# A change to a kernel

A Trainium2 kernel in raw Bass. Each change is traced through the code before it is run; then its result is given, and at the end why.

## The inputs

From the reference program:

~~~python
D_MODEL = 1024
BATCH = 1
SEQ = 256
DEPTH = 2
D_FF = 2816
NORM_EPS = 1e-6
NSA_HEADS = 8
NSA_KV_HEADS = 2
NSA_GROUP = NSA_HEADS // NSA_KV_HEADS
NSA_HEAD_DIM = 64
CMP_BLOCK = 32
CMP_STRIDE = 16
SEL_BLOCK = 64
SEL_TOPK = 16
WINDOW = 512
Q_BLOCK = 128
ROPE_THETA = 10000.0
FORCE_SCORE = 1e4
SSD_HEADS = 16
SSD_HEAD_DIM = 64
SSD_D_INNER = SSD_HEADS * SSD_HEAD_DIM
SSD_GROUPS = 2
SSD_STATE = 128
SSD_CONV = 4
SSD_CHUNK = 128
SSD_NORM_EPS = 1e-5
RWKV_HEAD_DIM = 64
RWKV_HEADS = D_MODEL // RWKV_HEAD_DIM
DECAY_LORA = 64
AAA_LORA = 64
GATE_LORA = 160
RWKV_GN_EPS = 64e-5
N_EVEN = (DEPTH + 1) // 2
N_ODD = DEPTH // 2
NSA_Q_W = NSA_HEADS * NSA_HEAD_DIM
NSA_KV_W = NSA_KV_HEADS * NSA_HEAD_DIM
SSD_XBC = SSD_D_INNER + 2 * SSD_GROUPS * SSD_STATE
IN_SPLITS = (NSA_Q_W, NSA_KV_W, NSA_KV_W, NSA_KV_W, NSA_KV_W, NSA_KV_W, NSA_KV_W,
             NSA_HEADS * 3, SSD_D_INNER, SSD_XBC, SSD_HEADS)
IN_WIDTH = sum(IN_SPLITS)
MIX_OUT_WIDTH = NSA_Q_W + SSD_D_INNER
def setup_inputs(seed=0):
    out = dict(first_inputs(seed))
    for name, value in second_inputs(seed + 1).items():
        if name != "x":
            out[name + "_2"] = value
    return out
def setup_inputs(seed=0):
    import zlib
    import numpy as np
    out = dict(_drawn_inputs(seed))
    spreads = {}
    factors = {'a_cmp_pe_k': 8.0,
     'a_cmp_pe_v': 8.0,
     'c_w1': 8.0,
     'c_w2': 8.0,
     'c_ln_b': 3.984,
     'norm_g_2': 6.185,
     'lam_q2_2': 8.0,
     'subln_g_2': 8.0,
     'final_g_2': 2.672}
    for name, (base, spread) in spreads.items():
        noise = np.random.default_rng([zlib.crc32(name.encode()), seed]).standard_normal(out[name].shape)
        drawn = base * np.exp(spread * noise) if base else spread * noise
        out[name] = __import__('jax').numpy.asarray(drawn.astype(out[name].dtype))
    for name, factor in factors.items():
        out[name] = (out[name] * factor).astype(out[name].dtype)
    return out
~~~

## The kernel

This version passes the check below. Parts that the changes do not touch are left out, as marked.

~~~python
import numpy as np
import concourse.bass as bass
from concourse import mybir
from contextlib import ExitStack
F32 = mybir.dt.float32
ALU = mybir.AluOpType
ACT = mybir.ActivationFunctionType
AX = mybir.AxisListType.X
P = 128
S = 256
T = S // P
D = 1024
KD = D // P
# ... lines 14 to 24 left out
SH = 16
# ... lines 26 to 39 left out
def constants():
# ... lines 41 to 62 left out
    tok = i[:, None, None] + P * np.arange(T)[None, :, None]
# ... lines 64 to 83 left out
        at = self.top if start is None else start
# ... lines 85 to 87 left out
def plan_weights(d):
    plan, at = [], {}
# ... lines 90 to 94 left out
        at[key] = len(plan)
# ... lines 96 to 100 left out
    for layer in range(2):
        ffn(("ffn", 2 * layer), d["ffn1_w_gate"][layer], d["ffn1_w_up"][layer], d["ffn1_w_down"][layer])
        if layer == 0:
# ... lines 104 to 113 left out
            plan.append([(P, (0, 256), (KD, 24), wk[:, :, GL0:GL0 + 24]), (P, (24, 256), (KD, 16), wk[:, :, DT0:DT0 + 16])])
            plan.append([((64 * i, 64 * i + 64), 0, (32, 64), d[n][0].rearrange("(l d) e -> d l e", d=64))
                         for i, n in enumerate(("a_cmp_w1_k", "a_cmp_w1_v"))])
            for c in range(6):
                plan.append([wide(w, XBC0 + 256 * c)])
            for c in range(4):
                plan.append([wide(w, Z0 + 256 * c)])
            at["mixer_out"] = len(plan)
            for c in range(6):
                plan.append([tall(d["ab_w_out"][0], 2 * c)])
        else:
            at["rwkv"] = len(plan)
            square = lambda n: [[wide(d[n][0], 256 * c)] for c in range(4)]
            k_part, r_part = square("c_w_k"), square("c_w_r")
            plan += k_part[:3]
            plan.append([(P, 0, (KD, 64), d["c_w1"][0].rearrange("(k p) n -> p k n", p=P)),
                         (P, 512, (KD, 64), d["c_a1"][0].rearrange("(k p) n -> p k n", p=P))])
            plan.append([(64, 0, (1, D), d["c_w2"][0].rearrange("p (o n) -> p o n", o=1)),
                         ((64, P), 0, (1, D), d["c_a2"][0].rearrange("p (o n) -> p o n", o=1))])
            plan.append(k_part[3])
# ... lines 134 to 141 stand in the diff
        ffn(("ffn", 2 * layer + 1), d["ffn2_w_gate"][layer], d["ffn2_w_up"][layer], d["ffn2_w_down"][layer])
    for layer in range(2):
        at[("hybrid", layer)] = len(plan)
        for c in (0, 2, 4, 1, None, 3, 5, 8, 10, 12, 9, 11, 13, 6, 7, 14, 15):
            plan.append([wide(d["w_in_2"][layer], 4096, 8) if c is None else wide(d["w_in_2"][layer], 256 * c)])
        at[("hybrid_out", layer)] = len(plan)
        for c in range(4):
            plan.append([tall(d["w_out_2"][layer], 2 * c)])
    return plan, at
def model_kernel(nc, d, out, stop=None):
    ctx = ExitStack()
    with ctx:
        def sb(name, shape):
# ... lines 155 to 158 left out
        x = sb("x", [P, T, D])
        xm = sb("xm", [META, D])
        hT = sb("hT", [P, KD, L2])
        gains = sb("gains", [P, 12, D])
# ... lines 163 to 165 left out
        small = sb("small", [P, 512])
        arena = sb("arena", [P, 18656])
        more = sb("more", [P, 2048])
        ps = ctx.enter_context(nc.psum_tensor("ps", [P, 8, 512], F32))
        def const(name, rows=P):
            o, n = CONST[name]
            return cst[0:rows, o:o + n]
        ident, ones = const("ident"), const("ones")
# ... lines 174 to 184 left out
        slot_used = sem("slot_used")
        stage_done = sem("stage_done")
        to_dve, dve_out = sem("to_dve"), sem("dve_out")
        to_act, act_out = sem("to_act"), sem("act_out")
# ... lines 189 to 194 left out
        plan, at = plan_weights(d)
# ... lines 196 to 203 left out
        def step_end(eng, turn):
            eng.drain().then_inc(stage_done, 1)
# ... lines 206 to 218 left out
        def group(o, pairs, frees=0):
            for i, (l, r) in enumerate(pairs):
                last = nc.tensor.matmul(o, l, r, start=(i == 0), stop=(i == len(pairs) - 1))
                if i == 0 and frees:
                    last.then_inc(slot_used, int(frees))
            return last
        def bank_d(n):
            return ps[:, (n - 1) % 4, :]
        def bank_a(n):
            return ps[:, 4 + (n - 1) % 4, :]
        def slot8(n, w=256):
            return ring[:, n % NSLOT, 0:KD * w].rearrange("p (k n) -> p k n", k=KD)
        def slot2(n):
            return ring[:, n % NSLOT, :].rearrange("p (c n) -> p c n", c=2)
        def take_slot(pe, n):
            pe.wait_ge(slot_in[n % NSLOT], slot_value[n])
        def load_slot(sp, n):
            if n >= NSLOT:
                sp.wait_ge(slot_used, n - NSLOT + 1)
# ... lines 238 to 287 left out
        def x_norm_act(act, t, first=False):
# ... lines 289 to 291 left out
            nc.scalar.activation(x_ss[:, t:t + 1], x_ss[:, t:t + 1], ACT.Sqrt, scale=1.0 / D, bias=eps1).then_inc(x_rooted, 1)
# ... lines 293 to 296 left out
        def meta_norm_act(act, new):
# ... lines 298 to 300 left out
            nc.scalar.activation(m_ss, m_ss, ACT.Sqrt, scale=1.0 / D, bias=eps1[0:META]).then_inc(m_rooted, 1)
# ... lines 302 to 331 left out
        def y_dve(dve, t, post, gain):
            z = xn[:, t, :]
            dve.wait_ge(y_done, dve_y())
            nc.vector.tensor_tensor(z[:, 512:1024], ps[:, 2 * t + 1, :], gains[:, gain, 512:1024], ALU.mult).then_inc(y_z, 1)
            y_bias_dve(dve, t, 0, post)
            nc.vector.tensor_tensor(z[:, 0:512], ps[:, 2 * t, :], gains[:, gain, 0:512], ALU.mult).then_inc(y_z, 1)
# ... lines 338 to 349 left out
        def hybrid_end_act(act, col):
            nc.scalar.preload_act_table(ACT.Sqrt)
            if col is None:
# ... lines 353 to 358 left out
                nc.scalar.activation(x_ss[:, 1:2], y_ss[:, 1:2], ACT.Sqrt, scale=1.0 / D, bias=y_bias[:, 0:1]).then_inc(x_rooted, 1)
# ... lines 360 to 379 left out
        def hybrid_final_dve(dve):
# ... lines 381 to 393 left out
            nc.vector.tensor_scalar(y_bias[:, 0:1], y_ss[:, 0:1], 1.0 / D, 1e-6, ALU.mult, ALU.add).then_inc(y_bias_in, 1)
# ... lines 395 to 397 left out
        def product_pe(pe, s0, nk, lag, lhs, meta=False, ready=lambda k: None, amid=lambda: None, final=False, ahead=0, banks=lambda: None):
            def rows(t, k, halves=(0, 1)):
# ... lines 400 to 411 left out
            for k in range(nk - lag):
# ... lines 413 to 417 left out
                if k % 2 == 1:
                    m.then_inc(slot_used, 1)
            for t in tiles:
# ... lines 421 to 426 left out
                for k in range(nk - lag, nk):
# ... lines 428 to 434 left out
                    if t == T - 1 and k % 2 == 1 and k < nk - 1:
                        m.then_inc(slot_used, 1)
                m.then_inc(y_done, 1)
            pe.drain().then_inc(slot_used, 1)
# ... lines 439 to 461 left out
        def ffn_pe(pe, call, between):
# ... lines 463 to 469 left out
            def direct(t):
                for w in range(2):
                    take_slot(pe, s0 + w)
                    for i in range(2):
                        for k in range(KD):
                            m = nc.tensor.matmul(ps[:, 4 + w, 256 * i + P * t:256 * i + P * (t + 1)], slot8(s0 + w)[:, k, i * P:(i + 1) * P],
                                                 hT[:, k, h_cols(t)], start=(k == 0), stop=(k == KD - 1))
                            if t == 1 and w == 1 and i == 0 and k == 0:
                                m.then_inc(slot_used, 1)
                    if t == 1:
                        m.then_inc(gu_done, 1)
            def raw_first(q):
# ... lines 482 to 485 left out
                for w in range(2):
                    take_slot(pe, n + w)
                    first, m = product(gu_a[:, w, 0], w_part(n + w, 0, 0), h_part(0, 0))
                    if w == 0 and q > 1:
                        first.then_inc(slot_used, 1)
# ... lines 491 to 497 left out
            def mixed_first(q):
                n, u = s0 + 2 * q, 10 * call + q - 1
                gu_a, gu_b = gu_banks(q)
                for i, v in ((1, 0), (2, 1), (3, 2)):
                    pe.wait_ge(h_sums, 4 * call + i)
                    for w in range(2):
# ... lines 504 to 506 left out
                        if q == 1 and i == 1 and w == 0:
                            first.then_inc(slot_used, 1)
# ... lines 509 to 626 left out
        def ffn_dve(dve, call, post_col, gain, meta, b1=6, early=lambda dve, part: None):
# ... lines 628 to 670 left out
            g0, g1 = gains[:, gain, 0:512], gains[:, gain, 512:1024]
# ... lines 672 to 722 left out
        def rows(v):
# ... lines 724 to 879 left out
        def mixer_pe(pe):
# ... lines 881 to 898 left out
            def turn_d():
                n = pe_d()
                if n > 4:
                    pe.wait_ge(dve_out, n - 4)
                return bank_d(n)
# ... lines 904 to 938 left out
            for l in range(32):
                for hs in (slice(0, 64), slice(64, P)):
                    m = nc.tensor.matmul(ps[hs, 6, 0:30], w1[hs, l, :], blk[hs, l, :, :], start=(l == 0), stop=(l == 31),
                                         skip_group_check=True)
# ... lines 943 to 946 left out
            for p in range(STEPS):
# ... lines 948 to 1000 left out
                if 0 <= u < len(UNITS):
# ... lines 1002 to 1008 left out
                    rows, half = slice(32 * j, 32 * j + 32), slice((j % 2) * 64, (j % 2) * 64 + 64)
# ... lines 1010 to 1045 left out
        def x_job_pe(pe, job):
            kind = job[0]
            if kind == "norm":
# ... lines 1049 to 1053 left out
                group(ps[:, 6, 0:S], [(ones, zr[:, 4 * g + i, :]) for i in range(4)]).then_inc(nm_ready, 1)
# ... lines 1055 to 1090 left out
            else:
# ... lines 1092 to 1095 left out
                for hh in range(2):
                    h = 2 * i + hh
                    rows, hs = slice(64 * hh, 64 * hh + 64), slice(64 * h, 64 * h + 64)
                    nc.tensor.matmul(b[rows, 0:P], xd[0][:, hs], seg[:, (2 * q) % 4, h % 4, :], start=True, stop=True, skip_group_check=True)
                    nc.tensor.matmul(b[rows, P:S], xd[1][:, hs], seg[:, (2 * q + 1) % 4, h % 4, :], start=True, stop=False,
                                     skip_group_check=True)
# ... lines 1102 to 1210 left out
        def mixer_dve(dve):
            n0 = dve_u.n
            dve_u.n += len(UNITS)
            def next_d():
                n = dve_d()
                dve.wait_ge(to_dve, n)
                return bank_d(n)
            def rope(raw, tmp, rotated, cos, sin):
                nc.vector.tensor_tensor(tmp, rotated, sin, ALU.mult).then_inc(dve_out, 1)
                dlink(dve, nc.vector.tensor_tensor(raw, raw, cos, ALU.mult))
                dve.wait_ge(dve_out, dve_d.n)
# ... lines 1222 to 1307 left out
            for p in range(STEPS):
# ... lines 1309 to 1331 left out
                if p == 1:
                    nc.vector.tensor_copy(kcmp, next_d()[:, 0:30]).then_inc(dve_out, 1)
                    nc.vector.tensor_copy(vcmp[:, :, :], next_d()[:, 0:P].rearrange("p (g n) -> p g n", g=2)).then_inc(dve_out, 1)
# ... lines 1335 to 1339 left out
                if p == 2:
                    dve.wait_ge(m_zero, 2)
                    madd = const("cmpadd").rearrange("p (t o n) -> p t o n", t=T, o=1).broadcast_to([P, T, 4, NCMP])
                    for g in range(2):
                        m = nc.vector.tensor_tensor(pcmp[:, :, 4 * g:4 * g + 4, 0:NCMP],
                                                    next_d()[:, 0:8 * NCMP].rearrange("p (t h n) -> p t h n", t=T, h=4), madd, ALU.add)
                        m.then_inc(dve_out, 1)
                    dve.wait_ge(dve_out, dve_d.n)
# ... lines 1348 to 1365 left out
                if 0 <= u < len(UNITS):
                    t, j = UNITS[u]
                    n, half = n0 + u + 1, slice((j % 2) * 64, (j % 2) * 64 + 64)
                    dve.wait_ge(o_ready, n)
                    nc.vector.tensor_copy(mA[half].rearrange("p (g k) n -> p g k n", g=2)[:, :, j // 2, t * P:(t + 1) * P],
                                          ps[half, 6, 0:2 * P].rearrange("p (g n) -> p g n", g=2)).then_inc(o_taken, 1)
# ... lines 1372 to 1401 left out
            pool.wait_ge(m_zero, 2)
            nc.gpsimd.memset(cid[:, :, :].rearrange("p h n -> p (h n)"), 0.0).then_inc(m_zero, 1)
        def wide8(o):
            return arena[:, o:o + 2048].rearrange("p (k n) -> p k n", k=KD)
        def grow(i):
            return gains[:, i:i + 2, :].rearrange("p a (k n) -> p (a k) n", n=S)
        def bytok(a):
            return a.rearrange("p k n -> p (k n)").rearrange("p (t n) -> p t n", t=T)
        def flat(a):
            return a.rearrange("p k n -> p (k n)")
        wa = [wide8(2048 * i) for i in range(9)]
        w_xx, w_r, w_k, w_ep, w_a, w_rk = wa[0], wa[3], wa[4], wa[6], wa[7], wa[8]
        w_kk, w_c, w_em = grow(0), grow(2), grow(10)
# ... lines 1415 to 1428 stand in the diff
        hflat = hT[:, :, :].rearrange("p k n -> p (k n)")[:, 0:2048]
        at64 = hflat.rearrange("p (h n) -> p h n", h=32)
        at0 = more[0:32, 1024:2048].rearrange("p (h n) -> p h n", h=32)
        m32 = more[:, 1024:2048].rearrange("p (h n) -> p h n", h=32)
        t64 = flat(w_em).rearrange("p (h n) -> p h n", h=32)
        m64 = flat(w_c).rearrange("p (h n) -> p h n", h=32)
        tts = [flat(wa[1 + t]).rearrange("p (h n) -> p h n", h=SH) for t in range(T)]
        ry = hflat.rearrange("p (t n) -> p t n", t=T)
        btk, ktk = arena[:, 12288:13312], arena[:, 13312:14336]
        s0bd = gains[:, 10, :].rearrange("p (j n) -> p j n", j=KD)
        gA = [(arena[:, 768 * b:768 * (b + 1)] if b < 2 else gains[:, 2:4, :].rearrange("p a n -> p (a n)")[:, 768 * (b - 2):768 * (b - 1)])
              .rearrange("p (h w n) -> p h w n", h=2, w=3) for b in range(4)]
        rhs_sb = [arena[:, 1536 + P * b:1536 + P * (b + 1)] for b in range(4)]
        u_sb = [gains[:, 3, 512 + P * b:512 + P * (b + 1)] for b in range(4)]
        yadd = [gains[:, 11, :], more[:, 0:1024]]
        yT = wa[4]
        bonus = small[:, 384:416].rearrange("p (t h) -> p t h", t=T)
        mid = small[:, 416:432].rearrange("p (k t) -> p k t", t=T)
        emid, eend = small[:, 432:440], small[:, 440:448]
# ... lines 1448 to 1458 left out
        job = {}
        def rwkv_pe(pe):
            s = at["rwkv"]
            def turn_a(*name):
                n = pe_a()
                if n > 4:
                    pe.wait_ge(act_out, n - 4)
                job[name] = n
                return n
            def turn_d(*name):
                n = pe_d()
                if n > 4:
                    pe.wait_ge(dve_out, n - 4)
                job[name] = n
                return n
            def norm_product(j):
                pe.wait_ge(act_out, job["k", j])
                n = turn_d("ss", j)
                group(bank_d(n)[:, 0:S], [(const("blockones"), w_c[:, j, :])]).then_inc(to_dve, 1)
            def pair_scores(p2):
                pe.wait_ge(ax_ready, 2 * p2 + 2)
                o = [bank_a(turn_a("x", p2, 0)), bank_d(turn_d("x", p2, 1)) if p2 == 3 else bank_a(turn_a("x", p2, 1))]
                for t in range(T):
                    tk = slice(t * P, (t + 1) * P)
                    for i in range(2):
                        for hh in range(2):
# ... lines 1485 to 1487 left out
                            if t == 1 and i == 1:
                                m.then_inc(to_dve if p2 == 3 and hh == 1 else to_act, 1)
# ... lines 1490 to 1493 left out
            for t in range(T):
                for c in range(KD):
                    pe.wait_ge(mix_ready, KD * t + c + 1)
                    for j in range(4):
                        m = nc.tensor.matmul(bank_a(first[j])[:, t * P:(t + 1) * P], slot8(s + j // 2)[:, c, (j % 2) * P:(j % 2 + 1) * P],
                                             (mix_0[:, c, :], MB[0][:, c, P:S])[t], start=(c == 0), stop=(c == KD - 1))
                        if t == 1 and c == KD - 1:
                            m.then_inc(to_act, 1)
# ... lines 1502 to 1504 left out
            def tile_product(name, j, slot, m_in, frees):
# ... lines 1506 to 1508 left out
                group(bank_a(n)[:, 0:S], [(slot8(slot)[:, c, (j % 2) * P:(j % 2 + 1) * P], m_in[:, c, :]) for c in range(KD)], frees)\
                    .then_inc(to_act, 1)
            def rate_product(j):
                n = [turn_a("sig", j, 0), turn_a("sig", j, 1)]
                for i in range(2):
                    nc.tensor.matmul(bank_a(n[i])[:, 0:S], ring[64 * i:64 * i + 64, S_W2 % NSLOT, j * P:(j + 1) * P],
                                     low[64 * i:64 * i + 64, :], start=True, stop=True).then_inc(to_act, 1)
# ... lines 1516 to 1523 left out
            for c in range(KD):
                for i in range(2):
# ... lines 1526 to 1528 left out
                    if c == 0 and i == 0:
                        m.then_inc(slot_used, 1)
            m.then_inc(to_act, 1)
# ... lines 1532 to 1534 left out
            pe.wait_ge(act_out, job["low",])
# ... lines 1536 to 1540 left out
            tile_product("k", 7, S_K3, MB[0], 0)
# ... lines 1542 to 1547 left out
            pe.wait_ge(mix_ready, 6 * KD)
            for j in range(4):
                r_product(j)
            pair_scores(0)
            r_product(4)
            pair_scores(1)
            r_product(5)
            pair_scores(2)
            r_product(6)
            pair_scores(3)
            r_product(7)
            take_slot(pe, S_G)
            pe.wait_ge(mix_ready, 7 * KD)
# ... lines 1561 to 1567 stand in the diff
                n = turn_a("v", c4)
                for t in range(T):
                    m = group(bank_a(n)[:, t * 256:(t + 1) * 256],
                              [(MB[4][:, c, t * P:(t + 1) * P], slot8(S_V + c4)[:, c, :]) for c in range(KD)], 1 - t)
                m.then_inc(to_act, 1)
            s = S_V + 4
            pe.wait_ge(sc_dve, 1)
            for t in range(T):
                n = turn_d("m32", t)
                for h in range(SH):
                    ch = SH * t + h
                    for g in range(2):
                        m = nc.tensor.matmul(bank_d(n)[64 * g + 32:64 * g + 64, 32 * h:32 * h + 32],
                                             at0[:, ch, :] if g == 0 else at64[64:96, ch, 32:64], t64[64 * g:64 * g + 32, ch, 0:32],
                                             start=True, stop=True, skip_group_check=True)
# ... lines 1583 to 1605 stand in the diff
                pe.wait_ge(dve_out, job["m32", t])
                n = turn_d("t32", t)
                for h in range(SH):
                    ch = SH * t + h
                    for g in range(2):
# ... lines 1611 to 1646 stand in the diff
                for j4 in range(2):
                    n = turn_a("yt", t, j4)
                    for j in range(4):
                        k = 4 * j4 + j
                        if k % 2 == 0:
                            pe.wait_ge(y_gn, 4 * t + k // 2 + 1)
                        m = nc.tensor.transpose(bank_a(n)[:, j * P:(j + 1) * P], ry[:, t, k * P:(k + 1) * P], ident)
                    m.then_inc(to_act, 1)
                if t == 0:
                    pe.wait_ge(dve_out, pe_d.n)
                for k in range(KD):
                    if k % 4 == 0:
                        pe.wait_ge(act_out, job["yt", t, k // 4])
# ... lines 1660 to 1663 left out
                    for h in range(2):
                        m = nc.tensor.matmul(ps[:, 2 * t + h, :], yT[:, k, t * P:(t + 1) * P], slot2(s + k // 2)[:, k % 2, h * 512:(h + 1) * 512],
# ... lines 1666 to 1668 left out
                    elif t == 1 and k % 2 == 1:
                        m.then_inc(slot_used, 1)
            pe.drain().then_inc(slot_used, 1)
        def chunk_pe(pe, t, turn_a, turn_d):
            tk = slice(t * P, (t + 1) * P)
            for i in range(KD + 3):
                if i < KD:
                    j = i
                    n = [turn_d("g", t, j, 0), turn_d("g", t, j, 1)]
                    for w, (l, r) in enumerate(((w_k, w_r), (w_k, w_kk), (w_a, w_r))):
                        for hh in range(2):
# ... lines 1680 to 1682 left out
                            if w == 2:
                                m.then_inc(to_dve, 1)
                if 1 <= i <= KD:
                    j = i - 1
                    pe.wait_ge(dve_out, job["g", t, j, 1])
                    n = turn_a("rhs", t, j)
                    if t == 1:
                        pe.wait_ge(dve_out, job["s", j])
                        nc.tensor.matmul(bank_a(n)[:, 0:P], w_kk[:, j, tk], s0bd[:, j, :], start=True, stop=False, skip_group_check=True)
                    for hh in range(2):
                        m = nc.tensor.matmul(bank_a(n)[:, hh * 64:hh * 64 + 64], gA[j % 4][:, hh, 1, :],
                                             vtk[:, t, j * P + hh * 64:j * P + hh * 64 + 64], start=(t == 0), stop=True,
                                             skip_group_check=True)
                    m.then_inc(to_act, 1)
                if 2 <= i <= KD + 1:
                    j = i - 2
                    pe.wait_ge(act_out, job["rhs", t, j])
# ... lines 1700 to 1702 left out
                    m.then_inc(to_act, 1)
                if i >= 3:
                    j = i - 3
                    pe.wait_ge(act_out, job["u", t, j])
# ... lines 1707 to 1715 left out
                    m.then_inc(to_act, 1)
                    if t == 0:
                        n = turn_d("s", j)
                        group(bank_d(n)[:, 0:P], [(btk[:, j * P:(j + 1) * P], u_sb[j % 4]),
                                                  (ktk[:, j * P:(j + 1) * P], vtk[:, 0, j * P:(j + 1) * P])]).then_inc(to_dve, 1)
        def score_parts(bank, p2, hh):
            b = bank.rearrange("p (t i n) -> p t i n", t=T, i=2)
            hd = slice(4 * p2 + hh, 4 * p2 + hh + 3, 2)
            rows = [slice(32 * q, 32 * q + 32) for q in range(4)]
# ... lines 1725 to 1728 left out
        def rwkv_act(act):
            def next_a():
                n = act_a()
                act.wait_ge(to_act, n)
                return bank_a(n)
            def scores_out(p2):
                for hh in range(1 if p2 == 3 else 2):
# ... lines 1736 to 1741 left out
                    nc.scalar.activation(*corner, ACT.Copy).then_inc(act_out, 1)
            def key_root(j):
                act.wait_ge(dve_out, job["ss", j])
# ... lines 1745 to 1747 left out
            def k_out(j):
# ... lines 1749 to 1751 left out
                nc.scalar.activation(w_c[:, j, :], b, ACT.Square, scale=colB[:, 64 + j:65 + j]).then_inc(act_out, 1)
            def rate_out(j):
                nc.scalar.activation(w_ep[:, j, :], next_a()[:, 0:S], ACT.Sigmoid, bias=colB[:, 48 + j:49 + j]).then_inc(act_out, 1)
                alink(act, nc.scalar.activation(w_a[:, j, :], next_a()[:, 0:S], ACT.Sigmoid, bias=colB[:, 56 + j:57 + j]))
                nc.scalar.activation(MB[2][:, j, :], w_a[:, j, :], ACT.Identity, scale=colB[:, 72 + j:73 + j],
                                     bias=kfix[:, j:j + 1]).then_inc(act_out, 1)
            def r_out(j):
                nc.scalar.activation(w_r[:, j, :], next_a()[:, 0:S], ACT.Copy).then_inc(act_out, 1)
# ... lines 1760 to 1770 left out
            nc.scalar.activation(low[0:64, :], b[0:64, 0:S], ACT.Tanh).then_inc(act_out, 1)
# ... lines 1772 to 1797 left out
            key_root(6)
            decays(5)
            r_out(4)
            key_root(7)
            scores_out(1)
            decays(6)
            r_out(5)
            decays(7)
            scores_out(2)
            r_out(6)
            scores_out(3)
            r_out(7)
            alink(act, nc.scalar.activation(emid, mid[:, :, 1], ACT.Exp, scale=-DECAY))
# ... lines 1811 to 1817 stand in the diff
            act.wait_ge(solved, 1)
            act.wait_ge(tt_zero, 2)
            for b in range(4):
                rows = slice(32 * b, 32 * b + 32)
                m = nc.scalar.activation(tts[1][rows, :, rows], ttx[rows, :, SH:2 * SH].rearrange("p t h -> p h t"), ACT.Copy)
            m.then_inc(sc_act, 1)
            for t in range(T):
                for h in range(2):
                    nc.scalar.activation(gtk[:, t, h * 512:(h + 1) * 512], next_a(), ACT.Copy).then_inc(act_out, 1)
            for w in range(2):
                for j4 in range(2):
                    nc.scalar.activation((btk, ktk)[w][:, j4 * 512:(j4 + 1) * 512], next_a(), ACT.Copy).then_inc(act_out, 1)
            nc.scalar.preload_act_table_set(LN_EXP)
            for t in range(T):
                for i in range(KD + 3):
                    if 1 <= i <= KD:
                        nc.scalar.activation(rhs_sb[(i - 1) % 4], next_a()[:, 0:P], ACT.Copy).then_inc(act_out, 1)
                    if 2 <= i <= KD + 1:
                        nc.scalar.activation(u_sb[(i - 2) % 4], next_a()[:, 0:P], ACT.Copy).then_inc(act_out, 1)
                    if i >= 3:
                        nc.scalar.activation(ry[:, t, (i - 3) * P:(i - 2) * P], next_a()[:, 0:P], ACT.Copy).then_inc(act_out, 1)
# ... lines 1839 to 1847 left out
        def yt_out(act, t, j4):
            n = act_a()
            act.wait_ge(to_act, n)
            nc.scalar.activation(yT[:, 4 * j4:4 * j4 + 4, t * P:(t + 1) * P], bank_a(n).rearrange("p (k n) -> p k n", k=4), ACT.Copy)\
                .then_inc(act_out, 1)
# ... lines 1853 to 1878 left out
        def rwkv_dve(dve):
            col = lambda o, k: colB[:, o + k:o + k + 1]
            def next_d():
                n = dve_d()
                dve.wait_ge(to_dve, n)
                return bank_d(n)
# ... lines 1885 to 1904 left out
            def key_sum(j):
                nc.vector.tensor_scalar(w_c[:, j, :], next_d()[:, 0:S], 1e-24, None, ALU.max).then_inc(dve_out, 1)
            def rate_sum(j):
                dve.wait_ge(act_out, job["sig", j, 1])
# ... lines 1909 to 1917 left out
            dve.wait_ge(to_act, job["low",])
# ... lines 1919 to 1926 left out
            dve.wait_ge(to_act, job["k", 7])
# ... lines 1928 to 1939 left out
            for i in range(KD + 1):
                if i < KD:
                    j = i
                    unit_key(j)
                    nc.vector.tensor_tensor(w_k[:, j, :], MB[2][:, j, :], w_k[:, j, :], ALU.mult).then_inc(kp_ready, 1)
# ... lines 1945 to 1964 left out
            nc.vector.tensor_copy(*corner).then_inc(dve_out, 1)
# ... lines 1966 to 1969 left out
            for b, c in ((0, 0), (2, 0), (1, 32)):
                rows = slice(32 * b, 32 * b + 32)
                m = nc.vector.tensor_copy(t64[rows, :, c:c + 32], tx[rows, :, :].rearrange("p s h -> p h s"))
                if b == 2:
                    m.then_inc(sc_dve, 1)
            for t in range(T):
                b = next_d().rearrange("p (h n) -> p h n", h=SH)
                cs = slice(SH * t, SH * t + SH)
                nc.vector.tensor_copy(m32[32:64, cs, :], b[32:64])
                nc.vector.tensor_copy(m32[96:P, cs, :], b[96:P]).then_inc(dve_out, 1)
            dve.wait_ge(tt_zero, 3)
            for b in range(4):
# ... lines 1982 to 2003 stand in the diff
            mask3 = cst[:, CONST["upper"][0]:CONST["upper"][0] + 3 * P].rearrange("p (w n) -> p w n", w=3)
            nc.vector.memset(s0bd, 0.0)
            for t in range(T):
                for i in range(KD + 3):
                    if i < KD:
                        for hh in range(2):
                            b = next_d()
                            if i >= 4 or t == 1:
                                dve.wait_ge(to_act, job["y", t if i >= 4 else 0, (i - 4) % KD])
                            nc.vector.tensor_tensor(gA[i % 4][:, hh, :, :], b[:, 0:3 * P].rearrange("p (w n) -> p w n", w=3),
                                                    mask3, ALU.mult).then_inc(dve_out, 1)
                    if i >= 3 and t == 0:
                        j = i - 3
                        b = next_d()
                        for hh in range(2):
                            hs = slice(hh * 64, hh * 64 + 64)
                            m = nc.vector.tensor_scalar(s0bd[hs, j, hs], b[hs, hs], emid[hs, j:j + 1], None, ALU.mult)
                        m.then_inc(dve_out, 1)
# ... lines 2022 to 2035 left out
        def group_stats(dve, t, q):
            y = by_head(ry[:, t, 256 * q:256 * q + 256])
            mean, var, sq = gnm[:, t, 4 * q:4 * q + 4], gnv[:, t, 4 * q:4 * q + 4], by_head(ysq[q])
            dve.wait_ge(act_out, job["y", t, 2 * q + 1])
# ... lines 2040 to 2052 left out
        def rwkv_pool(pool):
            pool.wait_ge(mix_ready, KD + 1)
            nc.gpsimd.memset(more[:, 0:1024], 0.0).then_inc(pool_step, 1)
            pool.wait_ge(pool_step, 1)
            nc.gpsimd.memset(more[:, 0:1024:33], 1.0).then_inc(t_zero, 1)
            for j in range(KD):
                pool.wait_ge(kp_ready, j + 1)
                pool.wait_ge(e_done, 2 * j + 2)
                nc.gpsimd.tensor_tensor(w_k[:, j, :], w_k[:, j, :], w_em[:, j, :], ALU.mult).then_inc(krr, 1)
                pool.wait_ge(act_out, job["r", j])
                nc.gpsimd.tensor_tensor(w_r[:, j, :], w_r[:, j, :], w_c[:, j, :], ALU.mult).then_inc(krr, 1)
                pool.wait_ge(krr, 3 * j + 2)
                nc.gpsimd.tensor_tensor(w_rk[:, j, :], w_k[:, j, :], w_r[:, j, :], ALU.mult).then_inc(krr, 1)
            pool.wait_ge(ax_ready, KD)
            nc.gpsimd.memset(t64[0:32, :, 32:64], 0.0).then_inc(tt_zero, 1)
            pool.wait_ge(to_act, job["g1",])
            nc.gpsimd.memset(flat(wa[2]), 0.0).then_inc(tt_zero, 1)
            pool.wait_ge(to_act, job["v", 3])
            nc.gpsimd.memset(flat(wa[1]), 0.0).then_inc(tt_zero, 1)
            pool.wait_ge(bonus_in, 1)
            for t in range(T):
                pool.wait_ge(act_out, job["g2", t, 1])
                if t == 0:
                    pool.wait_ge(to_dve, job["t64", 1, 1])
# ... lines 2077 to 2081 left out
                nc.gpsimd.tensor_tensor(z, z, gains[:, LN_B, :], ALU.add).then_inc(pool_step, 1)
# ... lines 2083 to 2085 left out
                nc.gpsimd.tensor_tensor(gtk[:, t, :], gtk[:, t, :], gains[:, LN_G, :], ALU.mult).then_inc(yadd_ready, 1)
# ... lines 2087 to 2146 left out
        def hybrid_pe(pe, layer):
# ... lines 2148 to 2177 left out
            for p in range(4, len(FT)):
# ... lines 2179 to 2186 left out
                if p == len(FT) - 1:
                    pe.drain().then_inc(slot_used, 1)
                if p == 7:
                    take_slot(pe, s)
                    x_turn()
                    group(ps[0:8, 7, 0:L2], [(slot8(s, 8)[:, k, :], hT[:, k, :]) for k in range(KD)], frees=True).then_inc(x_ready, 1)
# ... lines 2193 to 2246 left out
                if p - 1 in norms:
# ... lines 2248 to 2250 left out
                    group(f_bank(layer, n)[:, lo:L2], [(ones, hsq[:, h % 2, lo:])]).then_inc(f_ready, 1)
# ... lines 2252 to 2527 left out
~~~

## The check

Each version is built for the chip and then run in the instruction-level simulator with its race detector on. The run must end, and the outputs must be finite and agree with the reference within bounds. A version can fail by a data race, a semaphore race, a deadlock, NaN or inf, wrong values, a read of memory that it has not written, or a refusal by the build. The simulator fills memory that was never written with NaN and refuses most reads of bytes that still belong to an earlier tile.

## Change 1, to the kernel above

~~~diff
--- before.py
+++ after.py
@@ -134,8 +134,8 @@
             plan += r_part
             plan.append([(P, 0, (KD, 160), d["c_g1"][0].rearrange("(k p) n -> p k n", p=P))])
             plan += square("c_w_v")
-            plan.append([(P, 0, (1, D), d["c_g2"][0][0:P, :].rearrange("p (o n) -> p o n", o=1)),
-                         (32, D, (1, D), d["c_g2"][0][P:160, :].rearrange("p (o n) -> p o n", o=1))])
+            plan.append([(P, 0, (1, D), d["c_g2"][0][0:P, :].rearrange("p (o n) -> p o n", o=1))] +
+                        [((32 * r, 32 * r + 32), D, (1, D), d["c_g2"][0][P:160, :].rearrange("p (o n) -> p o n", o=1)) for r in range(4)])
             at["rwkv_out"] = len(plan)
             for c in range(4):
                 plan.append([tall(d["c_w_o"][0], 2 * c)])
@@ -1415,14 +1415,14 @@
         vtk, gtk = bytok(wa[5]), bytok(wa[8])
         MU = [2, 1, 4, 0, 3, 5]
         MB = [wa[1], wa[2], wa[8], wa[5], wa[1], wa[2]]
-        low, sg1, sg2 = more[:, 1024:1280], gains[:, 9, 768:1024], gains[0:32, 9, 512:768]
+        low, sg1, sg2 = more[:, 1024:1280], gains[:, 9, 768:1024], gains[:, 9, 512:640]
         xdiag = arena[:, 0:1024].rearrange("p (t h) -> p t h", t=32)
         amat = arena[:, 1024:2048].rearrange("p (i j) -> p i j", i=32)
         tinv = more[:, 0:1024].rearrange("p (i j) -> p i j", i=32)
         prod = small[:, 128:384]
         csum = prod.rearrange("p (t n) -> p t n", t=T)
         rsel = hT[:, :, :].rearrange("p k n -> p (k n)")[:, 2048:2176]
-        bsum = more[64:80, 1024:1280]
+        bsum = small[:, 128:192]
         kfix = small[:, 480:488]
         ttx = arena[:, 0:1024].rearrange("p (t h) -> p t h", t=32)
         tx = arena[:, 1024:2048].rearrange("p (s h) -> p s h", s=32)
@@ -1561,7 +1561,11 @@
             g1 = ring[:, S_G % NSLOT, 0:KD * 160].rearrange("p (k n) -> p k n", k=KD)
             n = turn_a("g1")
             group(bank_a(n)[:, 0:S], [(g1[:, c, 0:P], MB[5][:, c, :]) for c in range(KD)], 1)
-            group(bank_a(n)[0:32, S:2 * S], [(g1[:, c, P:160], MB[5][:, c, :]) for c in range(KD)]).then_inc(to_act, 1)
+            for c in range(KD):
+                for r in range(4):
+                    m = nc.tensor.matmul(bank_a(n)[32 * r:32 * r + 32, S:S + P], g1[:, c, P:160], MB[5][:, c, (r // 2) * P:(r // 2 + 1) * P],
+                                         start=(c == 0), stop=(c == KD - 1), skip_group_check=True)
+            m.then_inc(to_act, 1)
             pe.wait_ge(mix_ready, 8 * KD)
             for c4 in range(4):
                 take_slot(pe, S_V + c4)
@@ -1583,23 +1587,51 @@
                 m.then_inc(to_dve, 1)
             pe.wait_ge(krr, 3 * KD)
             n = turn_d("bonus", 0)
-            group(bank_d(n)[64:80, 0:S], [(rsel[:, 16 * k:16 * k + 16], w_rk[:, k, :]) for k in range(KD)], 1).then_inc(to_dve, 1)
-            def g2_product(t, h):
-                n = turn_a("g2", t, h)
-                pe.wait_ge(act_out, job["g1",])
-                group(bank_a(n), [(sg1[:, t * P:(t + 1) * P], slot2(s)[:, 0, h * 512:(h + 1) * 512]),
-                                  (sg2[:, t * P:(t + 1) * P], slot2(s)[0:32, 1, h * 512:(h + 1) * 512])]).then_inc(to_act, 1)
+            for k in range(KD):
+                for g in range(4):
+                    m = nc.tensor.matmul(bank_d(n)[32 * g:32 * g + 16, 0:64], rsel[:, 16 * k:16 * k + 16], w_rk[:, k, 64 * g:64 * g + 64],
+                                         start=(k == 0), stop=(k == KD - 1), skip_group_check=True)
+                    if k == 0 and g == 0:
+                        m.then_inc(slot_used, 1)
+            m.then_inc(to_dve, 1)
             def bonus_rows():
                 pe.wait_ge(dve_out, job["bonus", 0])
-                n = turn_d("bonus", 1)
                 for t in range(T):
-                    m = nc.tensor.transpose(bank_d(n)[:, 16 * t:16 * t + 16], bsum[:, t * P:(t + 1) * P], ident[64:80, 64:80])
-                m.then_inc(to_dve, 1)
+                    n = turn_d("bonus", 1 + t)
+                    for half in range(2):
+                        rows = slice(64 * t + 32 * half, 64 * t + 32 * half + 16)
+                        m = nc.tensor.matmul(bank_d(n)[64 * half:64 * half + 64, 0:16], bsum[rows, :], ident[rows, rows],
+                                             start=True, stop=True, skip_group_check=True)
+                    m.then_inc(to_dve, 1)
+            def token_rows(w, j4):
+                n = turn_a("tok", w, j4)
+                for j in range(4):
+                    m = nc.tensor.transpose(bank_a(n)[:, j * P:(j + 1) * P], (w_a, w_k)[w][:, 4 * j4 + j, 0:P], ident)
+                m.then_inc(to_act, 1)
+            def m64_turn(q):
+                pe.wait_ge(dve_out, job["t32", q // 2])
+                return turn_d("m64", q // 2, q % 2)
+            def t64_turn(q):
+                pe.wait_ge(dve_out, job["m64", q // 2, q % 2])
+                return turn_d("t64", q // 2, q % 2)
+            def m64_product(n, q, i):
+                ch = 8 * q + i
+                return nc.tensor.matmul(bank_d(n)[64:P, 64 * i:64 * i + 64], at64[0:64, ch, :], t64[0:64, ch, :],
+                                        start=True, stop=True, skip_group_check=True)
+            def t64_product(n, q, i):
+                ch = 8 * q + i
+                return nc.tensor.matmul(bank_d(n)[0:64, 64 * i:64 * i + 64], m64[64:P, ch, :], tts[ch // SH][64:P, ch % SH, 64:P],
+                                        start=True, stop=True, skip_group_check=True)
             take_slot(pe, s)
-            g2_product(0, 0)
-            g2_product(0, 1)
-            g2_product(1, 0)
-            g2_product(1, 1)
+            pe.wait_ge(act_out, job["g1",])
+            quads = [(t, h) for t in range(T) for h in range(2)]
+            for t, h in quads:
+                nc.tensor.matmul(bank_a(turn_a("g2", t, h)), sg1[:, t * P:(t + 1) * P], slot2(s)[:, 0, h * 512:(h + 1) * 512],
+                                 start=True, stop=False)
+            for r, (t, h) in enumerate(quads):
+                rows = slice(32 * r, 32 * r + 32)
+                nc.tensor.matmul(bank_a(job["g2", t, h]), sg2[rows, :], slot2(s)[rows, 1, h * 512:(h + 1) * 512],
+                                 start=False, stop=True).then_inc(to_act, 1)
             pe.wait_ge(sc_dve, 2)
             pe.wait_ge(sc_act, 1)
             for t in range(T):
@@ -1611,36 +1643,34 @@
                         lo, hi = slice(64 * g, 64 * g + 32), slice(64 * g + 32, 64 * g + 64)
                         m = nc.tensor.matmul(bank_d(n)[lo, 32 * h:32 * h + 32], m32[hi, ch, :], tts[t][hi, h, hi],
                                              start=True, stop=True, skip_group_check=True)
+                        if ch == 0 and g == 0:
+                            m.then_inc(slot_used, 1)
                     m = nc.tensor.matmul(bank_d(n)[32:64, 32 * h:32 * h + 32], tts[t][32:64, h, 32:64], m32[32:64, ch, :],
                                          start=True, stop=True, skip_group_check=True)
                 m.then_inc(to_dve, 1)
-            for t in range(T):
-                pe.wait_ge(dve_out, job["t32", t])
-                for h8 in range(2):
-                    n = turn_d("m64", t, h8)
-                    for i in range(8):
-                        ch = SH * t + 8 * h8 + i
-                        m = nc.tensor.matmul(bank_d(n)[64:P, 64 * i:64 * i + 64], at64[0:64, ch, :], t64[0:64, ch, :],
-                                             start=True, stop=True, skip_group_check=True)
-                    m.then_inc(to_dve, 1)
-            for t in range(T):
-                for h8 in range(2):
-                    pe.wait_ge(dve_out, job["m64", t, h8])
-                    n = turn_d("t64", t, h8)
-                    for i in range(8):
-                        h = 8 * h8 + i
-                        m = nc.tensor.matmul(bank_d(n)[0:64, 64 * i:64 * i + 64], m64[64:P, SH * t + h, :], tts[t][64:P, h, 64:P],
-                                             start=True, stop=True, skip_group_check=True)
-                    m.then_inc(to_dve, 1)
+            token_rows(0, 0)
+            token_rows(0, 1)
+            for q in range(2):
+                n = m64_turn(q)
+                for i in range(8):
+                    m = m64_product(n, q, i)
+                m.then_inc(to_dve, 1)
+            for q in range(2):
+                n_m, n_t = m64_turn(q + 2), t64_turn(q)
+                for i in range(8):
+                    m = m64_product(n_m, q + 2, i)
+                    if i == 7:
+                        m.then_inc(to_dve, 1)
+                    m = t64_product(n_t, q, i)
+                m.then_inc(to_dve, 1)
+                token_rows(1, q)
+            for q in range(2, 4):
+                n = t64_turn(q)
+                for i in range(8):
+                    m = t64_product(n, q, i)
+                m.then_inc(to_dve, 1)
             bonus_rows()
-            pe.drain().then_inc(slot_used, 1)
             s += 1
-            for w in range(2):
-                for j4 in range(2):
-                    n = turn_a("tok", w, j4)
-                    for j in range(4):
-                        m = nc.tensor.transpose(bank_a(n)[:, j * P:(j + 1) * P], (w_a, w_k)[w][:, 4 * j4 + j, 0:P], ident)
-                    m.then_inc(to_act, 1)
             for t in range(T):
                 chunk_pe(pe, t, turn_a, turn_d)
             for t in range(T):
@@ -1811,7 +1841,7 @@
             nc.scalar.activation(eend, w_c[:, :, P - 1], ACT.Copy).then_inc(emid_done, 1)
             b = next_a()
             nc.scalar.activation(sg1, b[:, 0:S], ACT.Sigmoid)
-            nc.scalar.activation(sg2, b[0:32, S:2 * S], ACT.Sigmoid).then_inc(act_out, 1)
+            nc.scalar.activation(sg2, b[:, S:S + P], ACT.Sigmoid).then_inc(act_out, 1)
             for c in range(4):
                 m = nc.scalar.activation(vtk[:, :, c * 256:(c + 1) * 256], next_a().rearrange("p (t n) -> p t n", t=T), ACT.Copy)
                 m.then_inc(act_out, 1)
@@ -1982,22 +2012,28 @@
                 rows = slice(32 * b, 32 * b + 32)
                 m = nc.vector.tensor_copy(tts[0][rows, :, rows], ttx[rows, :, 0:SH].rearrange("p t h -> p h t"))
             m.then_inc(sc_dve, 1)
-            nc.vector.tensor_copy(bsum, next_d()[64:80, 0:S]).then_inc(dve_out, 1)
+            nc.vector.tensor_copy(bsum, next_d()[:, 0:64]).then_inc(dve_out, 1)
             for t in range(T):
                 b = next_d().rearrange("p (h n) -> p h n", h=SH)
                 cs = slice(SH * t, SH * t + SH)
                 nc.vector.tensor_copy(tts[t][0:32, :, 32:64], b[0:32])
                 nc.vector.tensor_copy(t64[32:64, cs, 0:32], b[32:64])
                 nc.vector.tensor_copy(tts[t][64:96, :, 96:P], b[64:96]).then_inc(dve_out, 1)
+            def m64_out(q):
+                b = next_d().rearrange("p (h n) -> p h n", h=8)
+                nc.vector.tensor_copy(m64[64:P, 8 * q:8 * q + 8, :], b[64:P]).then_inc(dve_out, 1)
+            def t64_out(q):
+                b = next_d().rearrange("p (h n) -> p h n", h=8)
+                nc.vector.tensor_copy(tts[q // 2][0:64, 8 * (q % 2):8 * (q % 2) + 8, 64:P], b[0:64]).then_inc(dve_out, 1)
+            m64_out(0)
+            m64_out(1)
+            for q in range(2):
+                m64_out(q + 2)
+                t64_out(q)
+            t64_out(2)
+            t64_out(3)
             for t in range(T):
-                for h8 in range(2):
-                    b = next_d().rearrange("p (h n) -> p h n", h=8)
-                    nc.vector.tensor_copy(m64[64:P, SH * t + 8 * h8:SH * t + 8 * h8 + 8, :], b[64:P]).then_inc(dve_out, 1)
-            for t in range(T):
-                for h8 in range(2):
-                    b = next_d().rearrange("p (h n) -> p h n", h=8)
-                    nc.vector.tensor_copy(tts[t][0:64, 8 * h8:8 * h8 + 8, 64:P], b[0:64]).then_inc(dve_out, 1)
-            nc.vector.tensor_copy(bonus, next_d()[:, 0:32].rearrange("p (t h) -> p t h", t=T)).then_inc(dve_out, 1)
+                nc.vector.tensor_copy(bonus[:, t, :], next_d()[:, 0:16]).then_inc(dve_out, 1)
             dve.wait_ge(dve_out, dve_d.n)
             dve.wait_ge(emid_done, 1)
             nc.vector.tensor_tensor(emid, emid, eend, ALU.mult).then_inc(bonus_in, 1)
~~~

### Trace

1. The hunks, in order.
- Plan: `c_g2` rows 128:160 are loaded four times into slot `s`, partitions 32r:32r+32, offset D; five DMAs instead of two.
- `sg2` becomes `gains[:, 9, 512:640]`, [128, 128]; `bsum` becomes `small[:, 128:192]`, inside `prod`/`csum`.
- g1 tail: four column tiles into `bank_a(n)[32r:32r+32, 256:384]`.
- Bonus product: four column tiles `[32g:32g+16, 0:64]`; `bonus_rows` takes two d-turns; g2 is split into four full matmuls, then four row tiles.
- `slot_used` moves from the removed drain to the first t32 matmul; m64/t64 interleave; `token_rows` moves earlier.
- ACT: the `sg2` sigmoid covers 128 partitions.
- DVE: `bsum` copy of all partitions, reordered m64/t64 copies, two bonus copies.

2. Load. The `(lo, hi)` partition form already exists in the plan, and the four destinations are disjoint. `slot_value` and the body of `load_slot` are left out, so the count of five completions cannot be checked.

3. g1 tail. Tile r reads tokens `(r // 2) * P`, so r = 0, 1 hold t = 0 and r = 2, 3 hold t = 1. `quads` is (0,0), (0,1), (1,0), (1,1), so t = r // 2 agrees. Do four open groups in one bank clear one another? The Trainium skill, "PSUM — Partial Sum Buffer", states that a start flag clears bits only over the quadrants written and that groups in different quadrants of a bank are independent; it warns against two groups in one quadrant, and here each has its own. The group on `[:, 0:S]` has ended before these starts, and only its bits, not its data, are cleared. ACT reads `b[:, S:S + P]`, all written. Other users of `gains[32:128, 9, 512:640]` are not among the printed lines.

4. g2. With `job["g1",]` = N, the v turns are N+1..N+4 and g2 takes N+5..N+8: four distinct banks, waiting on `act_out` N+1..N+4, the `vtk` copies, which need only earlier `to_act` values. `pe.wait_ge(act_out, job["g1",])` precedes the reads of `sg1` and `sg2`. Row tile r reads `sg2[rows, :]` and `slot2(s)[rows, 1, ...]` from the same start partition and adds onto its own bank, whose bits the full matmul set. `to_act` rises four times in quad order, and ACT copies `gtk[:, t, h*512:...]` in t, h order.

5. Bonus product. Tile g covers tokens 64g..64g+63 on partitions 32g..32g+15, K = 128, one quadrant each. Is the copy `next_d()[:, 0:64]` a read of unwritten PSUM on partitions 16:32, 48:64 and so on? `ps` is one raw tensor; `y_dve` reads `ps[:, 2t, :]` and `ps[:, 2t+1, :]` on all partitions after the earlier mixer output product, so banks 0..3 hold written data. The stale rows reach `bsum`, but `rows` takes only 0:16, 32:48, 64:80, 96:112.

6. `bonus_rows`. For t = 1, half = 0, `rows` is 64:80, which is g = 2, tokens 128..191, written to output partitions 0:64; half = 1 gives g = 3 on 64:128. `bsum[rows, :]` transposed times `ident[rows, rows]` is [64, 16], and `bonus[:, t, :]` receives token-major data as before. Do the two row tiles collide in one bank? The same skill page quotes the vendor that row tiles must not share a bank at once, and records the measured error for one bank and quadrant. The outputs here lie in quadrants 0-1 and 2-3, so the measured condition is not met.

7. `bsum` over `prod`/`csum`. The write follows `next_d()` for the bonus turn, which PE raises after `pe.wait_ge(sc_dve, 1)`, an increment DVE makes on a `t64` copy of `tx`. The lines that use `prod` and `csum` are left out. PE reads `bsum` after `wait_ge(dve_out, job["bonus", 0])`.

8. d-turn order, with m32 at B+1 and B+2. PE takes bonus B+3, t32 B+4 and B+5, m64(0) B+6, m64(1) B+7, m64(2) B+8, t64(0) B+9, m64(3) B+10, t64(1) B+11, t64(2) B+12, t64(3) B+13, bonus B+14 and B+15. DVE consumes `m64_out(0)`, `m64_out(1)`, `m64_out(2)`, `t64_out(0)`, `m64_out(3)`, `t64_out(1)`, `t64_out(2)`, `t64_out(3)` and two bonus copies, the same list. In the interleaved loop the m64 increment at `i == 7` precedes the t64 increment, matching B+8 before B+9.

9. Waits. Trip q = 0 needs `dve_out` B+5 and B+6; trip q = 1 needs B+5, B+6 and B+7; t64(2) needs B+8, t64(3) B+10, with bank waits B+8 and B+9. Every value belongs to a turn whose matmuls are already issued, so no cycle forms. The interleaved pair uses rows 0:64 and 64:128 with adjacent turns, hence separate banks. `t64_out` writes `tts[0:64]` while PE reads `tts[64:P]`; `m64_out(q + 2)` writes other `ch` columns than t64(q) reads. Pool's `job["t64", 1, 1]` is B+13, still the last t64 turn.

10. `slot_used`. The bonus increment is kept, and the drain's is replaced by one at `ch == 0 and g == 0`; `m` is reassigned afterwards, so the total is unchanged. Can slot `s` be reloaded while g2 still reads it? The Trainium skill, "TensorE: Matmul & The Clock Gate", states that matmuls start and end in program order, concurrent tiles included. The increment sits on a matmul issued after all eight g2 matmuls.

11. `token_rows`. Turns N+9..N+12 wait on `act_out` N+5..N+8. ACT makes those copies straight after `sc_act`, needing only `to_act`, so PE cannot starve them; ACT's order (g2, then w, j4) is unchanged. `w_k` is final at `wait_ge(krr, 3 * KD)`; the last writer of `w_a` is left out, while `pair_scores(3)` already waits on `ax_ready` 8. ACT now writes `btk`/`ktk`, arena 12288:14336, which is `w_ep`, earlier. The printed m32 to t64 phase touches `wa[1]`, `wa[2]`, `hflat`, `more` and `gains`, never `wa[6]`.

12. The removed drain carried no wait for another engine. DVE writes `gA[2]`, over `m64`, only after a later `to_dve`, and ACT writes `ry`, over `at64`, after a later `to_act`; both follow the reading matmuls by completion order.

13. No printed line yields a fault: counts, indices and bank turns agree. The open points rest on unseen lines (`slot_value`, row 9 of `gains`, `prod`). The riskiest new access is the reload of slot `s` without the drain, closed by `m.then_inc(slot_used, 1)` on the first t32 matmul; next come the shared bank in `bonus_rows`, closed by `64 * half:64 * half + 64`, and the wide `bsum` copy. The version should pass.

Verdict before the run: it passes the check (chance of passing: 71 in 100).

### Result

The version passed the check. It also gave the right result on a Trainium2 chip.

## Why change 1 passed

A near version failed with a data race:

~~~text
PsumBankConflict: PSUM bank conflict (core 0): PE WRITE(ps) and the earlier PE WRITE(ps) both use PSUM bank 1, partitions 0-31, and nothing orders them: the earlier instruction is PE instruction #3517 and engine PE is only synchronized with PE instructions through #3495. PSUM collision: two Tensor Engine matmuls from different row tiles (stationary operands at SBUF partitions 0 and 64, tiling mode 32x64) write the same PSUM bank quadrant (partitions 0-63 and 0-63) without ordering. The PE array runs different row tiles of one tiling mode concurrently; on trn2 this is NRT error 1004 (PSUM_COLLISION) at 4 or more fp32 columns per matmul and silently wrong sums at 1-2 columns.
[cut]
~~~

From that version to this one:

~~~diff
--- before.py
+++ after.py
@@ -1597,10 +1597,11 @@
             def bonus_rows():
                 pe.wait_ge(dve_out, job["bonus", 0])
-                n = turn_d("bonus", 1)
-                for g in range(4):
-                    rows = slice(32 * g, 32 * g + 16)
-                    m = nc.tensor.matmul(bank_d(n)[64 * (g % 2):64 * (g % 2) + 64, 16 * (g // 2):16 * (g // 2) + 16], bsum[rows, :],
-                                         ident[rows, rows], start=True, stop=True, skip_group_check=True)
-                m.then_inc(to_dve, 1)
+                for t in range(T):
+                    n = turn_d("bonus", 1 + t)
+                    for half in range(2):
+                        rows = slice(64 * t + 32 * half, 64 * t + 32 * half + 16)
+                        m = nc.tensor.matmul(bank_d(n)[64 * half:64 * half + 64, 0:16], bsum[rows, :], ident[rows, rows],
+                                             start=True, stop=True, skip_group_check=True)
+                    m.then_inc(to_dve, 1)
             def token_rows(w, j4):
                 n = turn_a("tok", w, j4)
@@ -2032,5 +2033,6 @@
             t64_out(2)
             t64_out(3)
-            nc.vector.tensor_copy(bonus, next_d()[:, 0:32].rearrange("p (t h) -> p t h", t=T)).then_inc(dve_out, 1)
+            for t in range(T):
+                nc.vector.tensor_copy(bonus[:, t, :], next_d()[:, 0:16]).then_inc(dve_out, 1)
             dve.wait_ge(dve_out, dve_d.n)
             dve.wait_ge(emid_done, 1)
~~~

The easiest place to break is `bonus_rows`, whose four matmuls are row tiles: `bsum[rows, :]` starts at partitions 0, 32, 64 and 96. The deciding rule stands in the message and, as measured, in the Trainium skill, "PSUM — Partial Sum Buffer": two row tiles of one tiling mode must not write one bank and quadrant unordered.

The near version took one turn, `turn_d("bonus", 1)`. There g = 0 (rows 0:16) and g = 2 (rows 64:80) both wrote `64 * (g % 2)` = partitions 0:64, kept apart only by columns 0:16 and 16:32. That matches "stationary operands at SBUF partitions 0 and 64" and "partitions 0-63 and 0-63". At 16 columns the message predicts error 1004 on a chip (not run). g = 1 and g = 3 likely clash alike on 64:128.

Here `n = turn_d("bonus", 1 + t)` gives each t its own turn, and `(n - 1) % 4` puts consecutive turns in different banks. Within a bank, `64 * half:64 * half + 64` separates the quadrants. DVE's `for t in range(T)` copy consumes both turns.

The vendor sentence quoted on that page bars row tiles from sharing a bank at all, which is stricter than the message; this version shares a bank across quadrants and was right on the chip.

The trace in hindsight. The cause was reached only in part. Step 13 calls the bank "closed by `64 * half:64 * half + 64`", but the near version had the same partition split and failed; the line it lacked is `turn_d("bonus", 1 + t)`. Step 6 tested the pair within one t, never rows 0 against rows 64; step 8 counted the turns B+14 and B+15 without drawing that link. Steps 6, 8 and 10 carried the forecast.



Steps 2, 3, 7 and 11 rested on left-out lines (`slot_value`, row 9 of `gains`, `prod`, `w_a`); the pass settles them for the check. The chip run showed no harm from the shared bank.

To carry over. When one matmul is split into row tiles (stationary operands at different start partitions), list bank and output quadrants for every pair of tiles, not only neighbours. Pairs of one tiling mode that share an output quadrant need different banks or an ordering between them; disjoint columns do not separate them.
